# A change to a kernel

A Trainium2 kernel in Tile for eight cores. Each change is traced through the code before it is run; then its result is given, and at the end why.

## The inputs

From the reference program:

~~~python
D_MODEL = 1024
BATCH = 1
SEQ = 512
DEPTH = 1
CHUNK = 64
EPS = 1e-6
D_RNN = 1024
RNN_BLOCKS = 8
RNN_BW = D_RNN // RNN_BLOCKS
CONV_W = 4
RG_C = 8.0
GLA_HEADS = 4
GLA_DK = 128
GLA_DV = 256
GLA_RANK = 16
GLA_TAU = 16.0
N_EXPERTS = 128
TOP_K = 8
D_EXPERT = 256
D_SHARED = 256
ROUTED_SCALE = 2.5
MOE_BLOCK = 64
IN_SPLITS = (D_RNN, D_RNN, GLA_HEADS * GLA_DK, GLA_HEADS * GLA_DK, GLA_HEADS * GLA_DV, GLA_HEADS * GLA_DV, GLA_RANK, D_MODEL, D_MODEL)
N_IN = 2 * D_RNN + 2 * GLA_HEADS * GLA_DK + 2 * GLA_HEADS * GLA_DV + GLA_RANK + 2 * D_MODEL
kernel_name = 'hybrid_rglru_gla_moe_adaln_encoder'
~~~

The reference program's inputs, by name, type and shape, before any split over the cores:

~~~text
x: bfloat16 [1, 512, 1024]
c: bfloat16 [1, 1024]
ada_w: bfloat16 [1, 1024, 6144]
ada_b: bfloat16 [1, 6144]
norm1_g: bfloat16 [1, 1024]
w_in: bfloat16 [1, 1024, 7184]
conv_w: bfloat16 [1, 4, 1024]
conv_b: bfloat16 [1, 1024]
rg_wa: bfloat16 [1, 8, 128, 128]
rg_ba: bfloat16 [1, 1024]
rg_wx: bfloat16 [1, 8, 128, 128]
rg_bx: bfloat16 [1, 1024]
rg_lambda: bfloat16 [1, 1024]
gla_w_up: bfloat16 [1, 16, 512]
gla_b_up: bfloat16 [1, 512]
gla_norm_g: bfloat16 [1, 4, 256]
w_branch_a: bfloat16 [1, 1024, 1024]
w_branch_b: bfloat16 [1, 1024, 1024]
w_out: bfloat16 [1, 1024, 1024]
norm2_g: bfloat16 [1, 1024]
router_w: bfloat16 [1, 1024, 128]
router_b: bfloat16 [1, 128]
exp_w_gu: bfloat16 [1, 128, 1024, 512]
exp_w_down: bfloat16 [1, 128, 256, 1024]
shared_w_gu: bfloat16 [1, 1024, 512]
shared_w_down: bfloat16 [1, 256, 1024]
final_g: bfloat16 [1024]
~~~

## The kernel

This version passes the check below. Parts that the changes do not touch are left out, as marked.

~~~python
import concourse.bass as bass
import concourse.tile as tile
from concourse import mybir
F32 = mybir.dt.float32
F32R = mybir.dt.float32r
BF = mybir.dt.bfloat16
F16 = mybir.dt.float16
I32 = mybir.dt.int32
U16 = mybir.dt.uint16
A = mybir.ActivationFunctionType
OP = mybir.AluOpType
AXX = mybir.AxisListType.X
G8 = [list(range(8))]
C8 = ("core_a", "core_b", "hbm")
HD = ("core_a", "core_b")
EPS = 1e-6
def input_shard_spec():
    return {
        "ada_w": (None, None, C8),
        "ada_b": (None, C8),
        "conv_w": (None, None, C8),
        "conv_b": (None, C8),
# ... lines 23 to 31 left out
def kernel(tc, ins, outs):
    nc = tc.nc
    pe, act, dve, pool, sp = nc.tensor, nc.scalar, nc.vector, nc.gpsimd, nc.sync
    out = outs[0]
    pid = nc.partition_id()
    vpid = nc.vector.partition_id()
    import contextlib
    st = contextlib.ExitStack()
    with st:
        P = st.enter_context(tc.tile_pool(name="main", bufs=1))
        DR = st.enter_context(tc.tile_pool(name="dram", bufs=1, space=bass.MemoryType.DRAM))
        PS = st.enter_context(tc.tile_pool(name="ps", bufs=8, space=bass.MemoryType.PSUM))
        TOP = 207 * 1024
        spans = [(0, TOP)]
        held = {}
        def T(name, shape, dt=F32, high=False):
            n = 1
            for v in shape[1:]:
                n *= v
            size = -(-n * mybir.dt.size(dt) // 64) * 64
            for j in (range(len(spans) - 1, -1, -1) if high else range(len(spans))):
                a, b = spans[j]
                if b - a >= size:
                    off = b - size if high else a
                    spans[j:j + 1] = [(a, off), (off + size, b)]
                    break
            else:
                raise ValueError(f"no room for {name} {size}: {spans} {sorted(held)}")
            spans[:] = [v for v in spans if v[1] > v[0]]
            held[name] = (off, off + size)
            return P.tile(list(shape), dt, name=name, offset=off)
        def free(*names):
            for nm in names:
                spans.append(held.pop(nm))
            spans.sort()
            out_ = []
            for a, b in spans:
                if out_ and out_[-1][1] == a:
                    out_[-1] = (out_[-1][0], b)
                else:
                    out_.append((a, b))
            spans[:] = out_
        ET = mybir.EngineType
        def warm(n):
            ps = bank("wm")
            for _ in range(n):
                pe.matmul(ps[:], onesb[:, 0:128], onesb[:])
        def after(inst, prev):
            tc.add_manual_dep(inst.ins, prev.ins.name, mybir.DependencyInfo(mybir.DependencyClass.Sync, mybir.DependencyReason.SCHED_ONLY))
        def bank(name, dt=F32, n=512):
            return PS.tile([128, n], dt, name=name, tag="ps")
        ones = T("ones", [128, 128])
        dve.memset(ones[:], 1.0)
        onesb = T("onesb", [128, 512], BF)
        dve.memset(onesb[:], 1.0)
        ident = T("ident", [128, 128])
        pool.affine_select(ident[:], ones[:], [[-1, 128]], OP.is_equal, 0.0, base=0, channel_multiplier=1)
        identb = T("identb", [128, 128], BF)
        pool.tensor_copy(identb[:], ident[:])
        suf = T("suf", [128, 128])
        pool.affine_select(suf[:], ones[:], [[-1, 128]], OP.is_gt, 0.0, base=0, channel_multiplier=1)
        pool.memset(suf[64:128, 0:64], 0.0)
        chind = T("chind", [128, 2])
# ... lines 95 to 97 left out
        onesr = T("onesr", [128, 128], F32R)
        dve.tensor_copy(onesr[:], ones[:])
        tiny = T("tiny", [128, 1])
        dve.memset(tiny[:], 1e-24)
        epst = T("epst", [128, 1])
        dve.memset(epst[:], EPS)
        half = T("half", [128, 1])
        dve.memset(half[:], 0.5)
# ... lines 106 to 114 left out
        W = T("W", [128, 8, 1040], F32R, True)
        WO = {"rx": 0, "k": 128, "v": 256, "lr": 384, "rg": 400, "q": 528, "og": 656, "ga": 784, "gb": 912}
        ltm = T("ltm", [128, 128])
        pool.affine_select(ltm[:], ones[:], [[-1, 128]], OP.is_gt, 0.0, base=0, channel_multiplier=1)
        tabi = T("tabi", [128, 8, 8, 2], I32)
        pool.iota(tabi[:, :, :, 0], [[1, 8], [16, 8]], base=0, channel_multiplier=0)
        pool.iota(tabi[:, :, :, 1], [[-1, 8], [16, 8]], base=15, channel_multiplier=0)
        tab = T("tab", [128, 128])
        pool.tensor_copy(tab[:], tabi[:].rearrange("p a b c -> p (a b c)"))
        ecoli = T("ecoli", [128, 1], I32)
        pool.iota(ecoli[:], [[0, 1]], base=0, channel_multiplier=1)
        ecol = T("ecol", [128, 1])
        pool.tensor_copy(ecol[:], ecoli[:])
        BLOCKS = [[(5, 0, 64, 0), (6, 64, 32, 0), (7, 96, 32, 0)], [(3, 0, 128, 0)], [(0, 0, 128, 0)], [(0, 0, 128, 128)],
                  [(2, 0, 128, 0)], [(4, 0, 64, 0), (2, 64, 64, 128)], [(1, 0, 128, 0)], [(1, 0, 128, 128)]]
        GROUPS = [[(r, o, n) for r, o, n, _ in BLOCKS[b]] for b in (0, 1, 2, 4, 5, 6)]
        GRPB = [0, 1, 2, 2, 3, 4, 5, 5]
        SLOT = [2, 0, 0, 1, 0, 3, 0, 1]
        MULTI = {0: 0, 5: 3}
# ... lines 134 to 138 left out
        iott = T("iott", [128, 512], F16)
        iotti = T("iotti", [128, 512], I32)
        pool.iota(iotti[:], [[1, 512]], base=0, channel_multiplier=0)
        pool.tensor_copy(iott[:], iotti[:])
        pci = T("pci", [128, 4], I32)
        pool.iota(pci[:, 0:2], [[128, 2]], base=0, channel_multiplier=1)
        for c_, b_ in ((2, 0), (3, 5)):
# ... lines 146 to 154 left out
        for lim, n_ in ((2, 64), (3, 64), (4, 64), (6, 32), (8, 32)):
            pool.tensor_scalar(capw[:], ecol[:], float(lim), float(n_), OP.is_lt, OP.mult)
            pool.tensor_tensor(capc[:], capc[:], capw[:], OP.add)
        segm = T("segm", [128, 5])
# ... lines 159 to 170 left out
        pool.tensor_scalar(dump[:], slotf[:, 0:1], 512.0, None, OP.add)
        zrow = T("zrow", [128, 5, 512], BF)
        pool.memset(zrow[:], 0.0)
        accd = [DR.tile([640, 512], BF, name=f"accd{h}") for h in range(2)]
        st.enter_context(tc.manual_schedule(engines={ET.SP}))
        def small(name, src, shape, dt=BF):
            t = T(name, shape, dt)
            sp.dma_start(t[:], src)
            return t
        def col(name):
            return ins[name][0].rearrange("(p o) -> p o", o=1)
        cT = small("cT", ins["c"][0].rearrange("(c p) -> p c", p=128), [128, 8])
        x4 = T("x4", [128, 4, 1024], BF, True)
        xv = ins["x"][0].rearrange("(i p) d -> p i d", p=128)
        for k in range(2):
            sp.dma_start(x4[:, 2 * k:2 * k + 2, :], xv[:, 2 * k:2 * k + 2, :])
        ada = T("ada", [128, 8, 768], BF, True)
        adav = ins["ada_w"][0].rearrange("(c p) n -> p c n", p=128)
        for a_, b_ in ((0, 6), (6, 8)):
            sp.dma_start(ada[:, a_:b_, :], adav[:, a_:b_, :])
        adab = small("adab", ins["ada_b"][0].rearrange("(t p) -> p t", p=128), [128, 6])
        n1g = small("n1g", ins["norm1_g"][0].rearrange("(c p) -> p c", p=128), [128, 8])
        win = ins["w_in"][0].rearrange("(c p) n -> p c n", p=128)
        GRP = ["lr", "rx", "k", "v", "rg", "og", "q", "ga", "gb"]
        wld = {}
        head = pid // 2
        OFF = {
            "rx": pid * 128, "rg": pid * 128 + 1024, "q": head * 128 + 2048, "k": head * 128 + 2560,
            "v": pid * 128 + 3072, "og": pid * 128 + 4096, "ga": pid * 128 + 5136, "gb": pid * 128 + 6160,
        }
        wst = {}
        for g in GRP:
            wst[g] = T("ws_" + g, [128, 8, 128 if g != "lr" else 16], BF, True)
        def load_g(g):
            wld[g] = sp.dma_start(wst[g][:], win[:, :, 5120:5136] if g == "lr" else win[:, :, bass.ds(OFF[g], 128)])
        load_g("rx")
        load_g("k")
        load_g("lr")
        convw = small("convw", ins["conv_w"][0].rearrange("j p -> p j"), [128, 4])
        convb = small("convb", col("conv_b"), [128, 1])
        sp.dma_start(wupb[0:16, :], ins["gla_w_up"][0])
        sp.dma_start(wupb[32:33, :], ins["gla_b_up"][0:1])
        lam = small("lam", col("rg_lambda"), [128, 1])
        rba = small("rba", col("rg_ba"), [128, 1])
        rbx = small("rbx", col("rg_bx"), [128, 1])
        wbr = {}
        chain = []
        def big(dst, src):
            d = sp.dma_start(dst, src)
            if len(chain) >= 2:
                after(d, chain[-2])
            chain.append(d)
            return d
        def fetch_w(n, ks=range(4)):
            if n not in wbr:
                wbr[n] = T(n, [128, 8, 1024], BF, True)
            for k in ks:
                big(wbr[n][:, 2 * k:2 * k + 2, :], ins[n][0].rearrange("(c p) n -> p c n", p=128)[:, 2 * k:2 * k + 2, :])
        f32s = {}
        def up(n, t):
            f = T(n + "_f", list(t.shape))
            pool.tensor_copy(f[:], t[:])
            f32s[n] = f
        dmy = T("dmy", [128, 1])
        cf = T("cf", [128, 8])
        csg = T("csg", [128, 8])
# ... lines 237 to 252 left out
        rwxr = T("rwxr", [128, 128], F32R)
        def conv_w(g):
            (act.copy if g in ("rx", "k") else pool.tensor_copy)(W[:, :, WO[g]:WO[g] + wst[g].shape[2]], wst[g][:])
        with tc.manual_schedule(engines={ET.PE, ET.Activation, ET.DVE, ET.Pool}):
            act.activation(csg[:], cT[:], A.Tanh, scale=0.5)
            dve.scalar_tensor_tensor(cf[:], csg[:], 1.0, cT[:], OP.add, OP.mult)
            dve.tensor_scalar(cf[:], cf[:], 0.5, None, OP.mult)
            dve.tensor_copy(cs[:, :, 0], cf[:])
            dve.tensor_tensor(cs[:, :, 1], cf[:], cs[:, :, 0], OP.subtract)
            act.activation(dmy[:], epst[:], A.Abs_reciprocal_sqrt)
            warm(24)
            for i in range(4):
                if i % 2 == 0:
                    act.activation(junk0[:], x4[:, i, :], A.Square, accum_out=ss[:, i:i + 1])
                else:
                    dve.scalar_tensor_tensor(junk1[:], x4[:, i, :], 1.0, x4[:, i, :], OP.mult, OP.mult, accum_out=ss[:, i:i + 1])
            act.activation(rs[:], ss[:], A.Abs_reciprocal_sqrt, bias=epst[:], scale=1.0 / 1024)
            dve.tensor_copy(rsh[:], rs[:])
            dve.tensor_tensor(rsl[:], rs[:], rsh[:], OP.subtract)
            for l, v in enumerate((rs, rsl)):
                for i in range(4):
                    if l == 1 and i % 2 == 1:
                        act.activation(dgr[:, l, i, :], identb[:], A.Copy, scale=v[:, i:i + 1])
                    else:
                        dve.tensor_scalar(dgr[:, l, i, :], identb[:], v[:, i:i + 1], None, OP.mult)
            with tc.collective(replica_groups=G8, shared_outs=[modv[:]], sems=1) as cc:
                xn = {}
                def x_t(c):
                    xn[c] = bank("xn")
                    for i in range(4):
                        for l in range(2):
                            pe.matmul(xn[c][:, i * 128:(i + 1) * 128], x4[:, i, c * 128:(c + 1) * 128], dgr[:, l, i, :], start=(l == 0), stop=(l == 1))
                def ada_mm(o, cs_):
                    for t in range(6):
                        for c in cs_:
                            pe.matmul(pm[:, o + 2 * t:o + 2 * t + 2], ada[:, c, t * 128:(t + 1) * 128], cs[:, c, :], start=(c == cs_[0]), stop=(c == cs_[-1]))
                for c in range(4):
                    x_t(c)
                up("adab", adab)
                up("n1g", n1g)
                act.copy(uf[:, 0, :], xn[0][:])
                x_t(4)
                act.copy(uf[:, 1, :], xn[1][:])
                x_t(5)
                pm = bank("pm")
                ada_mm(0, range(6))
                dve.tensor_reduce(modp[:], pm[:, 0:12].rearrange("p (t h) -> p t h", h=2), AXX, OP.add)
                dve.tensor_tensor(modp[:], modp[:], f32s["adab"][:], OP.add)
                ada_mm(12, range(6, 8))
                dve.tensor_reduce(mod[:], pm[:, 12:24].rearrange("p (t h) -> p t h", h=2), AXX, OP.add)
                modi = dve.tensor_tensor(mod[:], mod[:], modp[:], OP.add)
                x_t(6)
                x_t(7)
                for _ in range(6):
                    pe.matmul(pm[:], onesb[:, 0:128], onesb[:])
                conv_w("lr")
                conv_w("rx")
                conv_w("k")
                (r,) = cc.sems
                n = cc.remote_dma_broadcast_einops(modv[:], mod[:], remote_sem=r, repeat="R p f -> S p R f")
                cc.wait_inc(r, n, acquire=[modv[:]])
            relt = T("relt", [128, 2])
            load_g("v")
            after(wld["v"], modi)
            rwa = small("rwa", ins["rg_wa"][0, 0], [128, 128])
            rwx = small("rwx", ins["rg_wx"][0, 0], [128, 128])
            for g in GRP[4:]:
                load_g(g)
            gng = small("gng", ins["gla_norm_g"][0].rearrange("o p -> p o"), [128, 1])
            rbrow = small("rbrow", ins["router_b"][0:1, :].to_broadcast([128, 128]), [128, 128])
            rbc0 = small("rbc0", col("router_b"), [128, 1])
            n2g = small("n2g", ins["norm2_g"][0].rearrange("(c p) -> p c", p=128), [128, 8])
            xo = T("xo", [64, 1024], BF)
            sp.dma_start(xo[:], ins["x"][0][bass.ds(pid * 64, 64), :])
            sp.dma_start(accd[0][:].rearrange("(i p) d -> p i d", p=128), zrow[:])
            fetch_w("w_branch_a")
            fetch_w("w_branch_b")
            sp.dma_start(accd[1][:].rearrange("(i p) d -> p i d", p=128), zrow[:])
            mv = modv[:].rearrange("p r t -> p (r t)").rearrange("p (m c) -> p m c", m=6)
            dve.scalar_tensor_tensor(s1[:], mv[:, 1, :], 1.0, f32s["n1g"][:], OP.add, OP.mult)
            for c in range(8):
                src = uf[:, c, :] if c < 2 else xn[c][:]
                if c % 2 == 1:
                    act.activation(u[:, c, :], src, A.Identity, bias=mv[:, 0, c:c + 1], scale=s1[:, c:c + 1])
                else:
                    dve.tensor_scalar(u[:, c, :], src, s1[:, c:c + 1], mv[:, 0, c:c + 1], OP.mult, OP.add)
            act.activation(dmy[:], epst[:], A.Softplus)
            for n, t in (("convw", convw), ("convb", convb), ("lam", lam)):
                up(n, t)
            pool.tensor_copy(wup[:], wupb[:])
            conv_w("v")
            conv_w("rg")
            for n, t in (("rba", rba), ("rbx", rbx), ("gng", gng)):
                up(n, t)
            pool.tensor_copy(rwar[:], rwa[:])
            pool.tensor_copy(rwxr[:], rwx[:])
            rbcol = T("rbcol", [128, 1])
            pool.tensor_copy(rbcol[:], rbc0[:])
            up("n2g", n2g)
            for g in ("og", "q", "ga", "gb"):
                conv_w(g)
        free("x4", "ada", "junk0", "junk1", "dgr", "ws_lr", "ws_rx", "ws_k", "ws_v", "ws_q", "ws_og", "ws_rg", "ws_ga", "ws_gb")
        fetch_w("w_out", (0,))
        s2 = T("s2", [128, 8])
        g1h = T("g1h", [128, 8])
        def proj(g, ps=None):
            ps = ps or bank("pj_" + g)
            for c in range(8):
                pe.matmul(ps[:], W[:, c, WO[g]:WO[g] + 128], u[:, c, :], start=(c == 0), stop=(c == 7))
            return ps
        sndA = T("sndA", [128, 8, 64])
        rcvA = T("rcvA", [128, 8, 64])
        sndB = T("sndB", [128, 8, 128])
        rcvB = T("rcvB", [128, 8, 128])
        sndC = T("sndC", [128, 8, 128])
        rcvC = T("rcvC", [128, 8, 128])
        def slot(t, i):
            return t[:, :, 64 * i:64 * i + 64]
        def v3(ap):
            return ap.rearrange("p (s t) -> p s t", s=8)
        def X(name, dt=F32):
            return T(name, [128, 512], dt)
        def a2a(dst, src):
            with tc.collective(replica_groups=G8, shared_outs=[dst], sems=1) as cc:
                (r,) = cc.sems
                n = cc.remote_dma_broadcast_einops(dst, src, remote_sem=r, rearrange="R p S f -> S p R f")
                cc.wait_inc(r, n, acquire=[dst])
        def bc_t(v):
            return v.unsqueeze(2).to_broadcast([128, 8, 64])
        def dt_mm(name, w, hl, use):
            for hf in range(2):
                ps = bank(name)
                for d in range(4):
                    for cg in range(2):
                        for l in range(2):
                            for c in range(4 * cg, 4 * cg + 4):
                                pe.matmul(ps[:, d * 64:d * 64 + 64], w[:, c, (4 * hf + d) * 128:(4 * hf + d + 1) * 128], hl(c, l),
                                          start=(l == 0 and c == 0), stop=(l == 1 and c == 7))
                use(slice(4 * hf, 4 * hf + 4), ps[:, 0:256].rearrange("p (c t) -> p c t", c=4))
        with tc.manual_schedule(engines={ET.PE, ET.Activation, ET.DVE}):
            prx = proj("rx")
            act.copy(x0[:, 3:515], prx[:])
            sl = T("sl", [128, 1])
            act.activation(sl[:], f32s["lam"][:], A.Softplus, scale=-1.0)
            pk = [bank(f"pk{i}") for i in range(4)]
            lrs = T("lrs", [128, 4, 16])
            vv = T("vv", [128, 4, 128])
            for i in range(4):
                for c in range(8):
                    pe.matmul(pk[i][:, 0:272], u[:, c, i * 128:(i + 1) * 128], W[:, c, 128:400], start=(c == 0), stop=(c == 7))
                act.copy(lrs[:, i, :], pk[i][:, 256:272])
                act.copy(vv[:, i, :], pk[i][:, 128:256])
            prg = bank("prg")
            psu = bank("psu")
            pg = bank("pg")
            for c in range(8):
                pe.matmul(prg[:], W[:, c, WO["rg"]:WO["rg"] + 128], u[:, c, :], start=(c == 0), stop=(c == 7))
                if c == 3:
                    for i in range(4):
                        pe.transpose(psu[0:16, i * 128:(i + 1) * 128], lrs[:, i, :], ident[:])
                    act.copy(lrT[0:16, :], psu[0:16, :])
            for j in range(4):
                pe.matmul(pg[:, j * 128:(j + 1) * 128], lrT[:, j * 128:(j + 1) * 128], wup[:])
            cw = f32s["convw"]
            xr = X("xr")
            xrr = X("xrr", F32R)
            xrf = xrr[:].bitcast(F32)
            dve.tensor_scalar(xr[:], x0[:, 0:512], cw[:, 0:1], f32s["convb"][:], OP.mult, OP.add)
            la = X("la")
            act.activation(la[:], pg[:], A.Softplus, scale=-1.0)
            for j in range(1, 4):
                dve.scalar_tensor_tensor(xrr[:] if j == 3 else xr[:], x0[:, j:j + 512], cw[:, j:j + 1], xr[:], OP.mult, OP.add)
            hb2 = T("hb2", [128, 3])
            dve.tensor_scalar(hb2[:, 0:1], f32s["rba"][:], 0.5, None, OP.mult)
            dve.tensor_scalar(hb2[:, 1:2], f32s["rbx"][:], 0.5, None, OP.mult)
            dve.tensor_scalar(hb2[:, 2:3], f32s["gng"][:], 0.5 * 128.0 ** -0.5, None, OP.mult)
            nsp = T("nsp", [128, 1])
            dve.tensor_scalar(nsp[:], sl[:], -4.0, None, OP.mult)
            dve.scalar_tensor_tensor(s2[:], mv[:, 4, :], 1.0, f32s["n2g"][:], OP.add, OP.mult)
            dve.tensor_scalar(g1h[:], mv[:, 2, :], 0.5, None, OP.mult)
            act.activation(dmy[:], epst[:], A.Tanh)
            ptt = pk[0][:, 280:288]
            pq = prx
            def q_mm(cs_):
                for c in cs_:
                    pe.matmul(pq[:], W[:, c, WO["q"]:WO["q"] + 128], u[:, c, :], start=(c == 0), stop=(c == 7))
            q_mm(range(4))
            for i in range(4):
                pe.matmul(psu[:, i * 128:(i + 1) * 128], suf[:], la[:, i * 128:(i + 1) * 128])
            for i in range(4):
                pe.matmul(ptt[:, 2 * i:2 * i + 2], la[:, i * 128:(i + 1) * 128], chind[:])
            pr = pi = pg
            pe.matmul(pr[:], rwar[:], xrr[:])
            q_mm(range(4, 8))
            rkj = T("rkj", [128, 128])
            rk = T("rk", [128, 3])
            dve.scalar_tensor_tensor(rkj[:], rbrow[:], rbcol[:], ones[:], OP.is_gt, OP.mult, accum_out=rk[:, 0:1])
            dve.scalar_tensor_tensor(rkj[:], rbrow[:], rbcol[:], ltm[:], OP.is_equal, OP.mult, accum_out=rk[:, 1:2])
            dve.tensor_tensor(rk[:, 2:3], rk[:, 0:1], rk[:, 1:2], OP.add)
            selP = T("selP", [128, 128])
            dve.memset(selP[:], 0.0)
            dve.tensor_scalar(selP[:, 0:16], tab[:, bass.ds(vpid * 16, 16)], rk[:, 2:3], None, OP.is_equal)
            selPb = T("selPb", [128, 128], BF)
            dve.tensor_copy(selPb[:], selP[:])
            rg_r = X("rg_r")
            rg_i = X("rg_i")
            rg_t = X("rg_t")
            rg_a = X("rg_a")
            rg_m = X("rg_m")
            rg_s = X("rg_s")
            kde = X("kde")
            et = T("et", [128, 8])
            kd = T("kd", [128, 4, 128])
            g2t = X("g2t")
            act.activation(kde[:], psu[:], A.Exp, scale=-1.0 / 16)
            act.activation(et[:], ptt, A.Exp, scale=-1.0 / 16)
            act.activation(rg_r[:], pr[:], A.Tanh, bias=hb2[:, 0:1], scale=0.5)
            pe.matmul(pi[:], rwxr[:], xrr[:])
            act.activation(rg_a[:], rg_r[:], A.Exp, scale=nsp[:], bias=nsp[:])
            act.activation(rg_t[:], rg_r[:], A.Tanh, scale=nsp[:], bias=nsp[:])
            act.activation(rg_i[:], pi[:], A.Tanh, bias=hb2[:, 1:2], scale=0.5)
            for i in range(4):
                dve.tensor_tensor(kd[:, i, :], pk[i][:, 0:128], kde[:, i * 128:(i + 1) * 128], OP.mult)
            for g, parts in enumerate(GROUPS):
                for rr, o, n_ in parts:
                    pool.tensor_copy(selb[:, g, o:o + n_], selP[:, rr:rr + 1].to_broadcast([128, n_]))
            dve.tensor_tensor(rg_m[:], rg_a[:], rg_a[:], OP.mult)
            dve.scalar_tensor_tensor(rg_m[:], rg_m[:], 1.0, rg_t[:], OP.add, OP.mult)
            dve.memset(rg_m[:, 0:1], -1.0)
            act.activation(rg_s[:], rg_m[:], A.Abs_reciprocal_sqrt, scale=-0.25, bias=tiny[:])
            act.activation(g2t[:], prg[:], A.Gelu_apprx_tanh)
            xm = X("xm")
            pool.tensor_tensor(xm[:], xrf, rg_m[:], OP.mult)
            pog = proj("og", psu)
            pS = pk
            for ch in range(8):
                i, b = ch // 2, ch % 2
                pe.matmul(pS[b][:, i * 128:(i + 1) * 128], kd[64 * b:64 * b + 64, i, :], vv[64 * b:64 * b + 64, i, :])
            peid = pi
            pe.matmul(peid[0:1, 16:32], ecol[:], selP[:, 0:16])
            qT = X("qT")
            act.copy(qT[:], pq[:])
            sog = X("sog")
            act.activation(sog[:], pog[:], A.Tanh, scale=0.5)
            S = T("S", [128, 8, 128])
            dve.tensor_copy(S[:, 0, :], pS[0][:, 0:128])
            for ch in range(1, 8):
                i, b = ch // 2, ch % 2
                dve.scalar_tensor_tensor(S[:, ch, :], S[:, ch - 1, :], et[:, ch:ch + 1], pS[b][:, i * 128:(i + 1) * 128], OP.mult, OP.add)
            dve.scalar_tensor_tensor(rg_i[:], rg_i[:], 1.0, xm[:], OP.add, OP.mult)
            dve.scalar_tensor_tensor(rg_i[:], rg_i[:], -0.25, rg_s[:], OP.mult, OP.mult)
            hr = X("hr")
            dve.tensor_tensor_scan(hr[:], rg_a[:], rg_i[:], 0.0, OP.mult, OP.add)
            gx = X("gx")
            dve.tensor_tensor(gx[:], g2t[:], hr[:], OP.mult)
            eid = T("eid", [1, 16], I32)
            dve.tensor_copy(eid[:], peid[0:1, 16:32])
            pga = proj("ga", pk[2])
            sndh = sndA[:].bitcast(BF)
            dve.tensor_copy(sndh[:, :, 0:64], v3(gx[:]))
            dve.tensor_tensor(sndh[:, :, 64:128], v3(gx[:]), sndh[:, :, 0:64], OP.subtract)
            dve.scalar_tensor_tensor(sog[:], sog[:], 1.0, pog[:], OP.add, OP.mult)
            po = prg
            for ch in range(8):
                pe.matmul(po[:, ch * 64:ch * 64 + 64], S[:, ch, :], qT[:, ch * 64:ch * 64 + 64])
            act.activation(slot(sndC, 0), v3(pga[:]), A.Tanh, scale=0.5)
            osq = X("osq", F32R)
            act.activation(osq[:], po[:], A.Square, scale=128.0 ** -0.5)
            pss = pi
            pgb = pk[3]
            for c in range(8):
                if c == 4:
                    pe.matmul(pss[:], onesr[:], osq[:])
                pe.matmul(pgb[:], W[:, c, WO["gb"]:WO["gb"] + 128], u[:, c, :], start=(c == 0), stop=(c == 7))
            dve.scalar_tensor_tensor(slot(sndB, 0), v3(po[:]), hb2[:, 2:3], v3(sog[:]), OP.mult, OP.mult)
            act.copy(slot(sndB, 1), v3(pss[:]))
            act.activation(slot(sndC, 1), v3(pgb[:]), A.Tanh, scale=0.5)
            act.activation(dmy[:], epst[:], A.Abs_reciprocal_sqrt)
            with tc.collective(replica_groups=G8, shared_outs=[rcvA[:], rcvB[:], rcvC[:]], sems=3) as cc:
                def xch(i, dst, src):
                    return cc.remote_dma_broadcast_einops(dst[:], src[:], remote_sem=cc.sems[i], rearrange="R p S f -> S p R f")
                nA = xch(0, rcvA, sndA)
                nB = xch(1, rcvB, sndB)
                cc.wait_inc(cc.sems[0], nA, acquire=[rcvA[:]])
                nC = xch(2, rcvC, sndC)
                cc.wait_inc(cc.sems[1], nB, acquire=[rcvB[:]])
                rel = pool.tensor_copy(relt[:, 1:2], rcvB[:, 0, 0:1])
                cc.wait_inc(cc.sems[2], nC, acquire=[rcvC[:]])
            xoT = T("xoT", [128, 8, 64], BF)
            ptx = PS.tile([128, 8, 64], BF, name="ptx", tag="ps")
            for c in range(8):
                pe.transpose(ptx[:, c, :], xo[:, c * 128:(c + 1) * 128], identb[0:64, 0:64])
            r2 = slot(rcvB, 1).rearrange("p (h b) t -> p h b t", b=2)
            r1 = slot(rcvB, 0).rearrange("p (h b) t -> p h b t", b=2)
            orr = T("orr", [128, 4, 64])
            dve.tensor_tensor(orr[:], r2[:, :, 0, :], r2[:, :, 1, :], OP.add)
            free("W", "u", "xm", "lrs", "x0", "xr", "xrr", "rg_r", "rg_i", "rg_t", "rg_a", "rg_m", "hr", "la", "kde", "kd", "vv", "S", "qT", "sog", "gx", "g2t", "osq",
                 "sndA", "sndB", "sndC", "sl", "rg_s")
            eids = [nc.values_load(eid[0:1, r:r + 1], engines=[ET.SP], min_val=0, max_val=127) for r in range(8)]
            rw = T("rw", [128, 8, 128], BF)
            rwld = sp.dma_start(rw[:], ins["router_w"][0].rearrange("(c p) e -> p c e", p=128))
            after(rwld, rel)
            first = len(chain)
            fetch_w("w_out", (1, 2, 3))
            after(chain[first], rel)
            EG, ED = {}, {}
            def fetch(r):
                g = T(f"EG{r}", [128, 8, 512], BF)
                d = T(f"ED{r}", [128, 2, 1024], BF)
                for k in range(2):
                    big(g[:, 4 * k:4 * k + 4, :], ins["exp_w_gu"][0, bass.ds(eids[r], 1)].rearrange("o (c p) n -> p (o c) n", p=128)[:, 4 * k:4 * k + 4, :])
                big(d[:], ins["exp_w_down"][0, bass.ds(eids[r], 1)].rearrange("o (c p) n -> p (o c) n", p=128))
                EG[r], ED[r] = g, d
            sgu = T("sgu", [128, 8, 512], BF)
            sdn = T("sdn", [128, 2, 1024], BF)
            for k in range(2):
                big(sgu[:, 4 * k:4 * k + 4, :], ins["shared_w_gu"][0].rearrange("(c p) n -> p c n", p=128)[:, 4 * k:4 * k + 4, :])
            big(sdn[:], ins["shared_w_down"][0].rearrange("(c p) n -> p c n", p=128))
            for r in (5, 6):
                fetch(r)
            ed6 = chain[-1]
            act.activation(orr[:], orr[:], A.Abs_reciprocal_sqrt, bias=epst[:], scale=1.0 / 256)
            m1 = T("m1", [128, 8, 64])
            m2 = T("m2", [128, 8, 64])
# ... lines 577 to 579 left out
            for hh in range(2):
                o4 = on[:, 4 * hh:4 * hh + 4, :].rearrange("p (h b) t -> p h b t", b=2)
                for b in range(2):
                    dve.tensor_tensor(o4[:, :, b, :], r1[:, 2 * hh:2 * hh + 2, b, :], orr[:, 2 * hh:2 * hh + 2, :], OP.mult)
                act.copy(oin[:, 4 * hh:4 * hh + 4, 0, :], on[:, 4 * hh:4 * hh + 4, :])
            for hh in range(2):
                dve.tensor_tensor(oin[:, 4 * hh:4 * hh + 4, 1, :], on[:, 4 * hh:4 * hh + 4, :], oin[:, 4 * hh:4 * hh + 4, 0, :], OP.subtract)
            act.copy(xoT[:], ptx[:])
            def use_a(cs_, ps):
                dve.scalar_tensor_tensor(m1[:, cs_, :], slot(rcvC, 0)[:, cs_, :], 1.0, ps, OP.add, OP.mult)
            def use_b(cs_, ps):
                dve.scalar_tensor_tensor(m2[:, cs_, :], slot(rcvC, 1)[:, cs_, :], 1.0, ps, OP.add, OP.mult)
                dve.tensor_tensor(m1[:, cs_, :], m1[:, cs_, :], m2[:, cs_, :], OP.add)
                act.copy(min_[:, cs_, 0, :], m1[:, cs_, :])
                dve.tensor_tensor(min_[:, cs_, 1, :], m1[:, cs_, :], min_[:, cs_, 0, :], OP.subtract)
            h2 = T("h2", [128, 8, 64])
            h2s = T("h2s", [128, 8, 64])
            sq = T("sq", [128, 8, 64], F32R)
            def use_m(cs_, ps):
                dve.tensor_tensor(h2[:, cs_, :], ps, bc_t(g1h[:])[:, cs_, :], OP.mult)
                dve.tensor_tensor(h2[:, cs_, :], h2[:, cs_, :], xoT[:, cs_, :], OP.add)
                act.activation(sq[:, cs_, :], h2[:, cs_, :], A.Square)
                dve.tensor_tensor(h2s[:, cs_, :], h2[:, cs_, :], bc_t(s2[:])[:, cs_, :], OP.mult)
# ... lines 603 to 606 left out
            for c in range(8):
                dve.tensor_scalar(dg2[:, c, :], ident[:], mv[:, 5, c:c + 1], None, OP.mult)
            dt_mm("pmx", wbr["w_out"], lambda c, l: min_[:, c, l, :], use_m)
            pn = bank("pn")
            for c in range(8):
                pe.matmul(pn[:, 0:64], onesr[:], sq[:, c, :], start=(c == 0), stop=(c == 7))
            rs2 = T("rs2", [128, 64])
            act.activation(rs2[:], pn[:, 0:64], A.Abs_reciprocal_sqrt, bias=epst[:], scale=1.0 / 1024)
            act.activation(dmy[:], epst[:], A.Sigmoid)
            warm(5)
            u2 = T("u2", [128, 8, 64])
# ... lines 618 to 621 left out
            pool.tensor_tensor(u2[:], h2s[:], bc_t(mv[:, 3, :]), OP.add)
            dve.tensor_tensor(u2l[:], u2[:], u2h[:], OP.subtract)
            ptr = PS.tile([128, 1024], BF, name="ptr", tag="ps")
            for c in range(8):
                pe.transpose(ptr[0:64, c * 128:(c + 1) * 128], u2h[:, c, :], identb[:])
            urow = T("urow", [64, 1024], BF)
            act.copy(urow[:, 0:512], ptr[0:64, 0:512])
            dve.tensor_copy(urow[:, 512:1024], ptr[0:64, 512:1024])
            prt = bank("prt")
            for c in range(8):
                pe.matmul(prt[0:64, 0:128], u2h[:, c, :], rw[:, c, :], start=(c == 0), stop=False)
            for c in range(8):
                pe.matmul(prt[0:64, 0:128], u2l[:, c, :], rw[:, c, :], start=False, stop=(c == 7))
            sc = T("sc", [64, 128])
            act.activation(sc[:], prt[0:64, 0:128], A.Sigmoid)
            act.activation(dmy[:], epst[:], A.Silu)
            sel = T("sel", [64, 128])
            dve.tensor_tensor(sel[:], sc[:], rbrow[0:64, :], OP.add)
            t8 = T("t8", [64, 8])
            dve.max(t8[:], sel[:])
# ... lines 642 to 646 left out
            pmt = PS.tile([128, 64], BF, name="pmt", tag="ps")
# ... lines 648 to 654 left out
            wsum = T("wsum", [64, 1])
            dve.scalar_tensor_tensor(wt[:], msk[:], 1.0, sc[:], OP.mult, OP.mult, accum_out=wsum[:])
            dve.reciprocal(wsum[:], wsum[:])
            dve.tensor_scalar(wt[:], wt[:], wsum[:], 2.5, OP.mult, OP.mult)
            h2t = T("h2t", [128, 512])
            pht = bank("pht")
            for c in range(8):
                h, cc_ = c // 4, (c % 4) * 128
                pe.matmul(pht[64 * h:64 * h + 64, cc_:cc_ + 128], h2[:, c, :], ident[:])
            act.copy(h2t[:], pht[:])
            pwt = bank("pwt")
            pe.transpose(pwt[:, 0:64], wt[:], ident[0:64, 0:64])
            wtT = T("wtT", [128, 64], BF)
            dve.tensor_copy(wtT[:], pwt[:, 0:64])
        urows = DR.tile([512, 1024], BF, name="urows")
# ... lines 670 to 681 left out
        mallf = mall[:].rearrange("p r t -> p (r t)")
        free("w_branch_a", "w_branch_b", "w_out", "rcvA", "rcvB", "rcvC", "m1", "m2", "on", "sq", "oin", "min", "orr", "h2s", "u2", "u2l", "xo", "xoT")
        def ring(name, shape, dt, n=2):
            return [T(f"{name}{i}", shape, dt) for i in range(n)]
# ... lines 686 to 688 left out
        def glu(ps, m, i):
            act.activation(sgs[i % 2][0:m], ps[0:m, 0:256], A.Silu)
            dve.tensor_tensor(hhs[i % 2][0:m], sgs[i % 2][0:m], ps[0:m, 256:512], OP.mult)
            return hhs[i % 2]
        def tr(hh, m, i):
            pT = PS.tile([128, 2, 128], BF, name="pT", tag="ps")
            for k in range(2):
                pe.transpose(pT[:, k, 0:m], hh[0:m, k * 128:(k + 1) * 128], identb[0:m, 0:m])
            act.copy(hTs[i % 2][:, :, 0:m], pT[:, :, 0:m])
            return hTs[i % 2]
        NB = len(BLOCKS)
        lst = T("lst", [128, NB])
        gi = T("gi", [128, NB], I32)
        si = T("si", [128, NB], I32)
        sif = T("sif", [128, NB])
        wsl = T("wsl", [128, NB])
# ... lines 705 to 707 left out
        C = T("C", [128, 512], F32R)
        gth = {}
        hTm = T("hTm", [128, 2, 3, 128], BF)
        Mm = {b: T(f"Mm{b}", [128, len(BLOCKS[b]), 128], BF) for b in MULTI}
        pLs = {}
        ml = {b: T(f"ml{b}", [128, 128]) for b in MULTI}
        mj = T("mj", [128, 128])
        mw = T("mw", [128, 8])
        def e_ma(b):
            pLs[b] = bank("pL")
            pe.matmul(pLs[b][:, 0:128], ones[:], ml[b][:])
        def e_mb(b):
            pL = pLs[b]
            q0, n_ = MULTI[b], len(BLOCKS[b])
            dve.tensor_scalar(mw[:, 0:n_], segm[:, q0:q0 + n_], wsl[:, b:b + 1], None, OP.mult)
            for q in range(n_):
                dve.tensor_scalar(Mm[b][:, q, :], pL[:, 0:128], lst[:, b:b + 1], mw[:, q:q + 1], OP.is_equal, OP.mult)
            dve.scalar_tensor_tensor(mj[:], pL[:, 0:128], lst[:, b:b + 1], lower[b][:], OP.is_equal, OP.mult, accum_out=mw[:, 4:5])
            dve.tensor_scalar(mw[:, 5:6], mw[:, 4:5], 0.0, None, OP.is_gt)
        def e_ms(b):
            dve.tensor_tensor(mw[:, 6:7], dump[:], sif[:, b:b + 1], OP.subtract)
            dve.scalar_tensor_tensor(si[:, b:b + 1], mw[:, 6:7], mw[:, 5:6], sif[:, b:b + 1], OP.mult, OP.add)
        pwbs = {}
        def e_w(b):
            g = GRPB[b]
            if g not in pwbs:
                pwbs[g] = bank("pwb")
                pe.matmul(pwbs[g][:], selb[:, g, :], wallf)
            dve.scalar_tensor_tensor(junk[:], iott[:], lst[:, b:b + 1], pwbs[g][:], OP.is_equal, OP.mult, accum_out=wsl[:, b:b + 1])
        xgt = ring("xgt", [128, 8, 128], BF, 3)
        ybs = ring("yb", [128, 1024], BF, 3)
        def e_px(b):
            px = PS.tile([128, 8, 128], BF, name="px", tag="ps")
            for c in range(8):
                pe.transpose(px[:, c, :], xrow[:, b, c * 128:(c + 1) * 128], identb[:])
            dve.tensor_copy(xgt[b % 3][:], px[:])
        def e_gu(b):
            pgu = bank("pgu")
            for c in range(8):
                for r, o, m, _ in BLOCKS[b]:
                    n_ = min(m, BLOCKS[b][-1][2])
                    for o_ in range(o, o + m, n_):
                        pe.matmul(pgu[o_:o_ + n_, :], xgt[b % 3][:, c, o_:o_ + n_], EG[r][:, c, :], start=(c == 0), stop=(c == 7))
            return glu(pgu, 128, b)
        def e_tr(b, hh):
            if b not in MULTI:
                return tr(hh, 128, b)
            n_ = len(BLOCKS[b])
            for k in range(2):
                pT = bank("pT")
                for q in range(n_):
                    pe.matmul(pT[:, q * 128:(q + 1) * 128], hh[:, k * 128:(k + 1) * 128], Mm[b][:, q, :])
                (act.copy if k == 0 else dve.tensor_copy)(hTm[:, k, 0:n_, :], pT[:, 0:n_ * 128].rearrange("p (q s) -> p q s", q=n_))
            return hTm
# ... lines 762 to 779 left out
        first = len(chain)
# ... lines 781 to 819 left out
            def scat(b0, b1):
                dve.tensor_scalar(sif[:, b0:b1], lst[:, b0:b1], 512.0, slotf[:, 0:1], OP.is_ge, OP.mult)
                dve.tensor_tensor(sif[:, b0:b1], sif[:, b0:b1], lst[:, b0:b1], OP.add)
                dve.tensor_copy(si[:, b0:b1], sif[:, b0:b1])
            def diag(b):
                dve.tensor_scalar(ml[b][:], ident[:], lst[:, b:b + 1], None, OP.mult)
            def dedup(b):
                e_ma(b)
                e_w(b)
# ... lines 829 to 881 left out
        with tc.If(nc.values_load(flag[0:1, 0:1], min_val=0, max_val=1)):
# ... lines 883 to 892 left out
            for i in range(4):
                px = PS.tile([128, 8, 128], BF, name="px", tag="ps")
# ... lines 895 to 962 left out
~~~

## The check

Each version is built for the chip and then run in the instruction-level simulator with its race detector on. The run must end, and the outputs must be finite and agree with the reference within bounds. A version can fail by a data race, a semaphore race, a deadlock, NaN or inf, wrong values, a read of memory that it has not written, or a refusal by the build. The simulator fills memory that was never written with NaN and refuses most reads of bytes that still belong to an earlier tile. Tile gives a tile its slot at its first write; tiles of one tag take their slots in the order in which the code first writes them, while other ready work may be reordered; a deadlock over slots is found when the kernel is built.

## Change 1, to the kernel above

~~~diff
--- before.py
+++ after.py
@@ -191,7 +191,7 @@
         adab = small("adab", ins["ada_b"][0].rearrange("(t p) -> p t", p=128), [128, 6])
         n1g = small("n1g", ins["norm1_g"][0].rearrange("(c p) -> p c", p=128), [128, 8])
         win = ins["w_in"][0].rearrange("(c p) n -> p c n", p=128)
-        GRP = ["lr", "rx", "k", "v", "rg", "og", "q", "ga", "gb"]
+        GRP = ["lr", "rx", "k", "v", "rg", "q", "og", "ga", "gb"]
         wld = {}
         head = pid // 2
         OFF = {
@@ -305,7 +305,6 @@
                 x_t(7)
                 for _ in range(6):
                     pe.matmul(pm[:], onesb[:, 0:128], onesb[:])
-                conv_w("lr")
                 conv_w("rx")
                 conv_w("k")
                 (r,) = cc.sems
@@ -336,20 +335,22 @@
                     act.activation(u[:, c, :], src, A.Identity, bias=mv[:, 0, c:c + 1], scale=s1[:, c:c + 1])
                 else:
                     dve.tensor_scalar(u[:, c, :], src, s1[:, c:c + 1], mv[:, 0, c:c + 1], OP.mult, OP.add)
-            act.activation(dmy[:], epst[:], A.Softplus)
+            conv_w("lr")
             for n, t in (("convw", convw), ("convb", convb), ("lam", lam)):
                 up(n, t)
             pool.tensor_copy(wup[:], wupb[:])
             conv_w("v")
-            conv_w("rg")
-            for n, t in (("rba", rba), ("rbx", rbx), ("gng", gng)):
+            for n, t in (("rba", rba), ("rbx", rbx)):
                 up(n, t)
             pool.tensor_copy(rwar[:], rwa[:])
             pool.tensor_copy(rwxr[:], rwx[:])
+            for g in ("rg", "q", "og"):
+                conv_w(g)
+            up("gng", gng)
             rbcol = T("rbcol", [128, 1])
             pool.tensor_copy(rbcol[:], rbc0[:])
             up("n2g", n2g)
-            for g in ("og", "q", "ga", "gb"):
+            for g in ("ga", "gb"):
                 conv_w(g)
         free("x4", "ada", "junk0", "junk1", "dgr", "ws_lr", "ws_rx", "ws_k", "ws_v", "ws_q", "ws_og", "ws_rg", "ws_ga", "ws_gb")
         fetch_w("w_out", (0,))
@@ -425,7 +426,7 @@
             hb2 = T("hb2", [128, 3])
             dve.tensor_scalar(hb2[:, 0:1], f32s["rba"][:], 0.5, None, OP.mult)
             dve.tensor_scalar(hb2[:, 1:2], f32s["rbx"][:], 0.5, None, OP.mult)
-            dve.tensor_scalar(hb2[:, 2:3], f32s["gng"][:], 0.5 * 128.0 ** -0.5, None, OP.mult)
+            dve.tensor_scalar(hb2[:, 2:3], f32s["gng"][:], 128.0 ** -0.5, None, OP.mult)
             nsp = T("nsp", [128, 1])
             dve.tensor_scalar(nsp[:], sl[:], -4.0, None, OP.mult)
             dve.scalar_tensor_tensor(s2[:], mv[:, 4, :], 1.0, f32s["n2g"][:], OP.add, OP.mult)
@@ -479,21 +480,19 @@
             dve.tensor_tensor(rg_m[:], rg_a[:], rg_a[:], OP.mult)
             dve.scalar_tensor_tensor(rg_m[:], rg_m[:], 1.0, rg_t[:], OP.add, OP.mult)
             dve.memset(rg_m[:, 0:1], -1.0)
+            qT = X("qT")
+            act.copy(qT[:], pq[:])
             act.activation(rg_s[:], rg_m[:], A.Abs_reciprocal_sqrt, scale=-0.25, bias=tiny[:])
             act.activation(g2t[:], prg[:], A.Gelu_apprx_tanh)
             xm = X("xm")
             pool.tensor_tensor(xm[:], xrf, rg_m[:], OP.mult)
-            pog = proj("og", psu)
             pS = pk
             for ch in range(8):
                 i, b = ch // 2, ch % 2
                 pe.matmul(pS[b][:, i * 128:(i + 1) * 128], kd[64 * b:64 * b + 64, i, :], vv[64 * b:64 * b + 64, i, :])
+            pog = proj("og", psu)
             peid = pi
             pe.matmul(peid[0:1, 16:32], ecol[:], selP[:, 0:16])
-            qT = X("qT")
-            act.copy(qT[:], pq[:])
-            sog = X("sog")
-            act.activation(sog[:], pog[:], A.Tanh, scale=0.5)
             S = T("S", [128, 8, 128])
             dve.tensor_copy(S[:, 0, :], pS[0][:, 0:128])
             for ch in range(1, 8):
@@ -505,19 +504,18 @@
             dve.tensor_tensor_scan(hr[:], rg_a[:], rg_i[:], 0.0, OP.mult, OP.add)
             gx = X("gx")
             dve.tensor_tensor(gx[:], g2t[:], hr[:], OP.mult)
-            eid = T("eid", [1, 16], I32)
-            dve.tensor_copy(eid[:], peid[0:1, 16:32])
             pga = proj("ga", pk[2])
             sndh = sndA[:].bitcast(BF)
-            dve.tensor_copy(sndh[:, :, 0:64], v3(gx[:]))
             dve.tensor_tensor(sndh[:, :, 64:128], v3(gx[:]), sndh[:, :, 0:64], OP.subtract)
-            dve.scalar_tensor_tensor(sog[:], sog[:], 1.0, pog[:], OP.add, OP.mult)
             po = prg
             for ch in range(8):
                 pe.matmul(po[:, ch * 64:ch * 64 + 64], S[:, ch, :], qT[:, ch * 64:ch * 64 + 64])
-            act.activation(slot(sndC, 0), v3(pga[:]), A.Tanh, scale=0.5)
             osq = X("osq", F32R)
             act.activation(osq[:], po[:], A.Square, scale=128.0 ** -0.5)
+            sog = X("sog")
+            act.activation(sog[:], pog[:], A.Silu)
+            act.copy(sndh[:, :, 0:64], v3(gx[:]))
+            act.activation(slot(sndC, 0), v3(pga[:]), A.Tanh, scale=0.5)
             pss = pi
             pgb = pk[3]
             for c in range(8):
@@ -525,6 +523,8 @@
                     pe.matmul(pss[:], onesr[:], osq[:])
                 pe.matmul(pgb[:], W[:, c, WO["gb"]:WO["gb"] + 128], u[:, c, :], start=(c == 0), stop=(c == 7))
             dve.scalar_tensor_tensor(slot(sndB, 0), v3(po[:]), hb2[:, 2:3], v3(sog[:]), OP.mult, OP.mult)
+            eid = T("eid", [1, 16], I32)
+            dve.tensor_copy(eid[:], peid[0:1, 16:32])
             act.copy(slot(sndB, 1), v3(pss[:]))
             act.activation(slot(sndC, 1), v3(pgb[:]), A.Tanh, scale=0.5)
             act.activation(dmy[:], epst[:], A.Abs_reciprocal_sqrt)
~~~

### Trace

1. The diff hunk by hunk.
   - `GRP`: "q" and "og" change places, which alters the order of the `ws_` tiles and their loads.
   - `conv_w("lr")` leaves the collective block.
   - The next block drops `act.activation(dmy[:], epst[:], A.Softplus)`, puts `conv_w("lr")` there, and reorders the Pool conversions and `up("gng", gng)`.
   - `hb2[:, 2:3]` loses its factor 0.5.
   - `qT` is copied out of `pq` earlier on ACT; `proj("og", psu)` moves after the eight `pS` matmuls; the `sog` Tanh goes.
   - The `eid` copy and the DVE write of `sndh[:, :, 0:64]` leave their place; the DVE `sog` product goes; the `sndC` Tanh moves down; a Silu `sog` and an ACT copy into `sndh[:, :, 0:64]` come in.
   - The `eid` copy returns after the `gb` loop.

2. The `GRP` order. Does any group lose its load? "rx", "k" and "lr" are loaded by name, "v" after `modi`, and `for g in GRP[4:]` now gives rg, q, og, ga, gb: nine in all. `OFF` and `WO` are keyed by name, so only addresses and load order change. Both moved tiles are [128, 8, 128] BF, 2048 bytes per partition, so the space total is the same. Nothing wrong here.

3. `conv_w("lr")`. Its branch is `pool.tensor_copy`, reading `wst["lr"]`, loaded by `load_g("lr")`, and writing W columns 384 to 399. The first reader is the `pk[i]` matmul over `W[:, c, 128:400]`, which comes later in the code, so the dependence is recorded. "rg", "q", "og", "ga" and "gb" are each converted once on Pool, before `proj` or `q_mm` reads them. `up("gng", gng)` still precedes the `hb2` line that reads `f32s["gng"]`. `free("x4", ..., "ws_lr", ...)` follows all of them. Closed.

4. The dropped Softplus on `dmy`. Its output is a scratch column that is written again before any use in the printed lines. It serves to bring a table in early. The Trainium skill's ScalarE page says that a pass of the compiler back end puts a load before every activation that needs one, so the later `sl` Softplus does not rely on it.

5. The gate's arithmetic. Before: `sog` = (tanh(p/2) + 1) * p, times 0.5 * 128^-0.5 in `hb2[:, 2:3]`. Since silu(p) = 0.5 * p * (1 + tanh(p/2)), the new Silu with 128^-0.5 alone gives the same product. The only reader of `sog` is the `slot(sndB, 0)` line, which follows the Silu. The factor agrees.

6. `qT` and `pog`. `pq` is `prx`; its last matmul is in `q_mm(range(4, 8))`, earlier in the code than the new copy. Is `psu` free when `proj("og", psu)` starts? Its reader is the `kde` Exp, issued on ACT before, and `kd` and `pS` follow that. No tag is taken, since `ps` is passed. The banks stay pk[0], pk[1] for `pS`, pk[2] for `pga`, pk[3] for `pgb`. Closed by the `kde` line being earlier.

7. `sndh`. `sndh = sndA[:].bitcast(BF)` is [128, 8, 128]: in each of the 8 slots, columns 0:64 are the high half and 64:128 the low. The DVE order is now: `gx` product, then `dve.tensor_tensor(sndh[:, :, 64:128], v3(gx[:]), sndh[:, :, 0:64], OP.subtract)`. Who wrote `sndh[:, :, 0:64]` before that? The removed line `dve.tensor_copy(sndh[:, :, 0:64], v3(gx[:]))` stood directly above it. The new writer is `act.copy(sndh[:, :, 0:64], v3(gx[:]))`, later in the code: after the `po` matmuls, the `osq` Square and the Silu.

8. Could the later copy still run first? Tile takes dependences in the order of the code. Here the DVE read comes first, so the ACT copy is a write after that read and must wait for it. PE, ACT and DVE are under `manual_schedule`, so their own orders are fixed as well. Nothing can move the write ahead of the read.

9. Is there another writer of `sndA`? `sndA = T("sndA", [128, 8, 64])` is created after the free of "x4" and the others, and the printed section from there to the subtraction names it only in the `sndh` line. No memset and no DMA touches it, and no lines are left out in that stretch. The half read is therefore 64 BF columns per slot, 8 slots, 128 partitions, with no write under that name. The bytes are either never written, hence NaN, or left from an earlier tile that the first-fit placement reused. Both cases are a read of bytes that the tile does not own as written data. The low halves sent by `nA` would be `gx` minus that content.

10. `eid`. `peid = pi` receives `pe.matmul(peid[0:1, 16:32], ecol[:], selP[:, 0:16])`. Then `pss = pi`, and at c == 4 of the `gb` loop `pe.matmul(pss[:], onesr[:], osq[:])` writes all 512 columns of that same bank, partition 0 and columns 16:32 included. The `eid` copy used to precede this and now follows the loop and the `sndB` line.

11. So the copy reads, by dependence order, the sums of squares of `osq` in tokens 16 to 31, converted to I32, not the expert numbers. `values_load(eid[0:1, r:r + 1], ..., min_val=0, max_val=127)` then addresses `exp_w_gu` by them. This second fault gives wrong experts, or indices outside the range. It is met on every schedule, but after the subtraction in DVE order.

12. The remaining moves. The `sndC` slot 0 Tanh reads `pga`, finished in `pk[2]`, before the exchange; `osq` still precedes the `pss` matmul. The Silu reads `pog`, complete by then, and shares its bank only with ACT here. `xch(0, rcvA, sndA)` follows the ACT copy. No wait or semaphore line is altered.

13. Weighing. The read of the unwritten half of `sndA` is certain on every schedule, and comes first on DVE. The lost `eid` would give wrong routing, or indices outside the range, later. NaN in the output would be a consequence of the first fault. The forecast is that the check stops at the subtraction on a read of bytes never written under that tile.

Verdict before the run: it reads memory that it has not written, or goes out of bounds (chance of passing: 2 in 100).

### Result

The version read memory that it had not written, or went out of bounds.

~~~text
concourse.bass_interp.WorkerFailure: Worker process crashed during simulation: 1 (exit code 1), 2 (exit code 1), 3 (exit code 1), 4 (exit code 1), 5 (exit code 1), 6 (exit code 1), 7 (exit code 1), 8 (exit code 1)
Worker 1 raised RuntimeError: Attempt to read data for sbuf tensor sndA_539 (id: 102) accessed memory that's potentially conflicting with
- junk0_260 (line 62, id: 65)
(The other workers' errors are in this exception's `raised`, and on stderr.)
~~~

## Trying a fix

Steps 7 to 9 found this: the read of `sndA_539` (id 102) in worker 1 is the subtraction's, before any write, and its bytes still conflict with `junk0_260` (id 65, line 62). The subtraction must follow `act.copy`; the `eid` copy of steps 10 and 11 must precede the `pss` matmul.

~~~diff
--- before.py
+++ after.py
@@ -507,5 +507,4 @@
             pga = proj("ga", pk[2])
             sndh = sndA[:].bitcast(BF)
-            dve.tensor_tensor(sndh[:, :, 64:128], v3(gx[:]), sndh[:, :, 0:64], OP.subtract)
             po = prg
             for ch in range(8):
@@ -515,5 +514,8 @@
             sog = X("sog")
             act.activation(sog[:], pog[:], A.Silu)
+            eid = T("eid", [1, 16], I32)
+            dve.tensor_copy(eid[:], peid[0:1, 16:32])
             act.copy(sndh[:, :, 0:64], v3(gx[:]))
+            dve.tensor_tensor(sndh[:, :, 64:128], v3(gx[:]), sndh[:, :, 0:64], OP.subtract)
             act.activation(slot(sndC, 0), v3(pga[:]), A.Tanh, scale=0.5)
             pss = pi
@@ -524,6 +526,4 @@
                 pe.matmul(pgb[:], W[:, c, WO["gb"]:WO["gb"] + 128], u[:, c, :], start=(c == 0), stop=(c == 7))
             dve.scalar_tensor_tensor(slot(sndB, 0), v3(po[:]), hb2[:, 2:3], v3(sog[:]), OP.mult, OP.mult)
-            eid = T("eid", [1, 16], I32)
-            dve.tensor_copy(eid[:], peid[0:1, 16:32])
             act.copy(slot(sndB, 1), v3(pss[:]))
             act.activation(slot(sndC, 1), v3(pgb[:]), A.Tanh, scale=0.5)
~~~

The ACT copy now writes the high half before the DVE subtraction reads it, and both precede the send of `sndA`. The `eid` copy reads the expert numbers before `pss` reuses the bank. Its tile is still allocated directly after `sog`, so addresses and space totals stay the same. The new cross-engine waits form no cycle: the `eid` copy needs only the earlier `peid` matmul, and the ACT copy that the subtraction waits for, with the ACT and PE work ahead of it, needs only DVE work that stands before the subtraction. What remains is a later fault hidden by the early stop, or one in left-out lines. Chance of passing: 90 in 100.

The patched version was refused by the build.

~~~text
[INTERNAL_ERROR] [NCC_INLA001] Unhandled exception with message: === BIR verification failed ===
Reason: Instruction output is consumed by FP32r matmult I-548 but is not rounded to FP32r
Instruction: I-365
Opcode: TensorCopy
Instruction Source: (TensorCopy: I-365)Source Kernel "test_kernel:timed_kernel"File "kernel.py",line 293
~~~

### A second try, on top of the first

The first two faults no longer show; the build refuses a third. The message names the TensorCopy I-365 at line 293, which is `act.copy(uf[:, 0, :], xn[0][:])`. Its output counts as consumed by the FP32r matmul I-548 and is not rounded. The name `sndA_539` is close in number, so I-548 is likely an early matmul of `proj("rx")`, which reads `u`; `uf` is then likely an F32 view of `u`. The printed loop overwrites `u[:, 0, :]` later, yet the verifier holds the parked copy against the matmul; why the base version escaped this is not shown. One repair is to give the parked values a rounded write. Writing them through `u` does so as `conv_w` does for `W`, with no new space; line 295 has the same form and is mended alike.

~~~diff
--- before.py
+++ after.py
@@ -291,7 +291,7 @@
                 up("adab", adab)
                 up("n1g", n1g)
-                act.copy(uf[:, 0, :], xn[0][:])
+                act.copy(u[:, 0, :], xn[0][:])
                 x_t(4)
-                act.copy(uf[:, 1, :], xn[1][:])
+                act.copy(u[:, 1, :], xn[1][:])
                 x_t(5)
                 pm = bank("pm")
@@ -331,5 +331,5 @@
             dve.scalar_tensor_tensor(s1[:], mv[:, 1, :], 1.0, f32s["n1g"][:], OP.add, OP.mult)
             for c in range(8):
-                src = uf[:, c, :] if c < 2 else xn[c][:]
+                src = u[:].bitcast(F32)[:, c, :] if c < 2 else xn[c][:]
                 if c % 2 == 1:
                     act.activation(u[:, c, :], src, A.Identity, bias=mv[:, 0, c:c + 1], scale=s1[:, c:c + 1])
~~~

Both parked copies now have the dtype that the matmul takes, so the verifier should find every writer of `u` rounded. The loop reads the same bytes back through an F32 view and rewrites them in full. No tile is added, so the space total stays. Two of eight chunks are rounded twice, a small loss that could still tip an expert choice. The larger risk is that the refusal has a source in left-out lines. Chance of passing: 66 in 100.

The patched version passed the check.

The pass bears out the orders for `sndA` and `eid` and the rounded writes together; no hunk ran alone, nor was the patched version run on a chip. The patch cures the faults of `sndA` and `eid`. The rounded parking answers the build's refusal: the printed loop rewrites all eight chunks of `u` before `proj("rx")` reads them, so, if the two guesses below hold, no wrong value is shown to have come from the unrounded copies. Its cost is that two chunks are rounded twice. That `uf` is a view of `u` and that I-548 belongs to `proj("rx")` stay guesses at left-out lines and numbering. The refused build did not itself show the first two faults gone.

## Why change 1 failed

The check's rule decides the first stop: most reads of bytes that still belong to an earlier tile are refused until the new tile has written them. Before the change, a DVE copy directly above the subtraction wrote the half that it reads. By the code a chip would be harmed too: the low half would become `gx` minus stale bytes, a wrong residual sent to every core (not run).

The build's refusal gives a second rule, as the message puts it here: a TensorCopy whose output an FP32r matmul consumes has to round it to FP32r. The patched writes go through `u` and were accepted; why the base version passed with the same `uf` copies is not shown.

The trace in hindsight. Steps 7 to 9 decided the first run; the message settles step 9's open choice in favour of an earlier tile. Step 3 names `proj` or `q_mm` as the readers of all the groups it lists, but "rg" and "gb" are read by loops of their own; its order still holds. Step 11 is false where it says the late `eid` copy reads "the sums of squares of `osq`", but `osq` is already the Square of `po`, and `pss` is `onesr` times `osq`, so columns 16 to 31 hold sums of `osq` itself. The fault of steps 10 and 11 stands in the code but was not reached by the first run; the patched version copies `eid` before the `pss` matmul. The trace did not foresee the refusal over FP32r rounding, at a line that neither the change nor the first try touched.

To carry over. When a change moves a write to another engine or place, check that every read of those bytes still follows its new writer in code order, as the subtraction had to here: until the write, the tile's bytes may belong to a freed tile.
